# A change to a kernel

A Trainium2 kernel in Tile. Each change is traced through the code before it is run; then its result is given, and at the end why.

## The inputs

From the reference program:

~~~python
D_MODEL = 1024
BATCH = 1
SEQ = 512
DEPTH = 1
MLA_HEADS = 8
MLA_Q_RANK = 256
MLA_KV_RANK = 128
MLA_NOPE = 64
MLA_ROPE = 32
MLA_V = 64
ROPE_THETA = 10000.0
DSA_HEADS = 8
DSA_KV_HEADS = 2
DSA_HEAD_DIM = 64
IDX_HEADS = 8
IDX_DIM = 32
IDX_TOPK_MAX = 256
N_EXPERTS = 32
TOP_K = 4
D_EXPERT = D_MODEL
SWIGLU_ALPHA = 1.702
SWIGLU_LIMIT = 7.0
NORM_EPS = 1e-6
NEG_INF = -1e30
Q_BLOCK = 128
MOE_BLOCK = 128
MIX_WIDTH = MLA_HEADS * MLA_V + DSA_HEADS * DSA_HEAD_DIM
IN_SPLITS = (MLA_Q_RANK, MLA_KV_RANK, MLA_ROPE,
             DSA_HEADS * DSA_HEAD_DIM, DSA_KV_HEADS * DSA_HEAD_DIM, DSA_KV_HEADS * DSA_HEAD_DIM,
             IDX_HEADS * IDX_DIM, IDX_DIM, IDX_HEADS)
IN_WIDTH = sum(IN_SPLITS)
DEPTH_2 = 2
HEAD_DIM = 64
HGRN_WIDTH = D_MODEL // 4
HGRN_HEADS = HGRN_WIDTH // HEAD_DIM
HGRN_CHUNK = 64
FOURIER_WIDTH = D_MODEL // 4
FOURIER_GROUPS = FOURIER_WIDTH // HEAD_DIM
ATTN_WIDTH = D_MODEL // 2
ATTN_HEADS = ATTN_WIDTH // HEAD_DIM
D_FF = 4 * D_MODEL
def setup_inputs(seed=0):
    out = dict(first_inputs(seed))
    for name, value in second_inputs(seed + 1).items():
        if name != "x":
            out[name + "_2"] = value
    return out
def setup_inputs(seed=0):
    import zlib
    import numpy as np
    out = dict(_drawn_inputs(seed))
    spreads = {}
    factors = {'g_post_mix': 8.0,
     'g_pre_ffn': 3.311,
     'g_post_ffn': 8.0,
     'g_q_a': 8.0,
     'g_kv_a': 8.0,
     'b_router': 5.115,
     'b_mlp1': 8.0,
     'b_mlp2': 8.0,
     'attn_norm_w_2': 3.951,
     'hgrn_lower_bounds_2': 4.31,
     'final_norm_w_2': 2.705}
    for name, (base, spread) in spreads.items():
        noise = np.random.default_rng([zlib.crc32(name.encode()), seed]).standard_normal(out[name].shape)
        drawn = base * np.exp(spread * noise) if base else spread * noise
        out[name] = jnp.asarray(drawn.astype(out[name].dtype))
    for name, factor in factors.items():
        out[name] = (out[name] * factor).astype(out[name].dtype)
    return out
~~~

## The kernel

This version passes the check below. Parts that the changes do not touch are left out, as marked.

~~~python
import math
from contextlib import ExitStack
import numpy as np
import concourse.bass as bass
import concourse.tile as tile
from concourse import mybir
from concourse.bass import ds
F32 = mybir.dt.float32
F32R = mybir.dt.float32r
BF = mybir.dt.bfloat16
I32 = mybir.dt.int32
U8 = mybir.dt.uint8
AF = mybir.ActivationFunctionType
OP = mybir.AluOpType
AX = mybir.AxisListType
PSUM = bass.MemoryType.PSUM
DRAM = bass.MemoryType.DRAM
P = 128
S = 512
D = 1024
NT = S // P
KD = D // P
NE = 32
NB = 96
# ... lines 25 to 28 left out
def constants():
# ... lines 30 to 40 left out
    mult = np.zeros(d.shape)
# ... lines 42 to 51 left out
    c["dft"] = np.concatenate([v for g in tabs for v in (g[:P, 0::4], g[:P, 2::4], g[:P, 1::4], g[:P, 3::4],
                                                         g[P:2 * P, 1::4], g[P:2 * P, 3::4])], axis=1)
# ... lines 54 to 61 left out
def bcast_rows(ap, n):
    return bass.AP(tensor=ap.tensor, offset=ap.offset, ap=[[0, P], [1, n]])
class K:
    def __init__(self, tc, A, out, dbg=None, upto=99):
        self.tc, self.nc, self.A, self.out, self.dbg, self.upto = tc, tc.nc, A, out, dbg or {}, upto
# ... lines 67 to 69 left out
    def split(self, hi, lo, src, engine=None):
        nc = self.nc
        nc.scalar.activation(hi, src, AF.Copy)
# ... lines 73 to 78 left out
    def rsqrt_mean(self, pool, ss, n, width):
        DVE = self.nc.vector
# ... lines 81 to 86 left out
        ti = t.bitcast(I32)
        DVE.tensor_single_scalar(ti, a.bitcast(I32), 1, OP.logical_shift_right)
        DVE.tensor_scalar(y.bitcast(I32), ti, -1.0, float(0x5F3759DF), OP.mult, OP.add)
        for _ in range(3):
# ... lines 91 to 100 left out
        return pool.tile([P, 4, 512], F32, name="raw")
    def wload(self, src2d, k0, nk, cols):
        n = sum(c for _, c in cols)
# ... lines 104 to 110 left out
    def wsplit(self, hp, lp, raw, kt=4, engine=None):
        nk, n = raw.shape[1], raw.shape[2]
        h = hp.tile([P, kt, 512], F32R, name="whi")[:, :nk, :n]
# ... lines 114 to 116 left out
    def build(self):
        tc = self.tc
        with ExitStack() as ctx:
            E = ctx.enter_context
            self.cp = E(tc.tile_pool(name="consts", bufs=1))
            self.dr = E(tc.tile_pool(name="dr", bufs=1, space=DRAM))
            self.sm = E(tc.tile_pool(name="small", bufs=2, reuse_waits="tile"))
            self.xs = self.cp.tile([P, NT, D], F32, name="xs")
            self.raw = E(tc.tile_pool(name="rawp", bufs=3, reuse_waits="tile"))
            self.rawx, self.nraw = None, 0
            with tc.tile_pool(name="cq", bufs=1, side="right", reuse_waits="tile") as self.cq:
                with tc.tile_pool(name="ps", bufs=1, space=PSUM) as self.ps:
                    self.first_block()
                self.hip = E(tc.tile_pool(name="hip", bufs=2, reuse_waits="tile"))
                self.lop = E(tc.tile_pool(name="lop", bufs=2, reuse_waits="tile"))
                if self.upto >= 2:
                    with tc.tile_pool(name="psm", bufs=1, space=PSUM) as self.ps:
                        self.moe()
                self.ps = E(tc.tile_pool(name="ps2", bufs=1, space=PSUM))
# ... lines 136 to 138 left out
    def pa(self, name="pa"):
        return self.ps.tile([P, 512], F32, name=name, tag="a", bufs=4)
    def pb(self, name="pb"):
        return self.ps.tile([P, 512], F32, name=name, tag="b", bufs=2)
    def py(self, name="py"):
        return self.ps.tile([P, 512], F32, name=name, tag="y", bufs=2)
    def first_block(self):
        nc, tc, A, cp, cq = self.nc, self.tc, self.A, self.cp, self.cq
        DVE, ACT, PE, POOL = nc.vector, nc.scalar, nc.tensor, nc.gpsimd
# ... lines 148 to 154 left out
        self.bhd = self.dr.tile([64, 2 * D], F32, name="bhd")
        self.gall = cq.tile([P, P], F32, name="gall")
        with tc.tile_pool(name="pjd", bufs=1, reuse_waits="tile") as pjd:
# ... lines 158 to 184 left out
            posi = k1.tile([8, P], I32, name="posi")
            nc.scalar.dma_start(posi[0:4, :], A["positions"].rearrange("a (r p) -> (a r) p", p=P))
            nc.scalar.dma_start(posi[4:8, :], A["positions_2"].rearrange("a (r p) -> (a r) p", p=P))
            posk = k1.tile([P, S], I32, name="posk")
# ... lines 189 to 206 left out
            pc = self.py()
# ... lines 208 to 265 left out
            with tc.tile_pool(name="pr", bufs=1, side="right", reuse_waits="tile") as pr:
                qd = pr.tile([P, 8, S], F32R, name="qd")
                kd = pr.tile([P, 2, 2, S], F32R, name="kd")
                ym = pr.tile([P, NT, S], F32, name="ym")
                dist = pr.tile([P, 1280], F32, name="dist")
                c4 = ExitStack()
                pq = c4.enter_context(tc.tile_pool(name="pq", bufs=1, side="right", reuse_waits="tile"))
                self.latent_inputs(pq, cl)
                self.rope_tables(pq, posi, frq)
                self.constants_on_chip(pq)
# ... lines 276 to 279 left out
                vdT = pq.tile([P, S], F32, name="z", bufs=2)
# ... lines 281 to 285 left out
                def rest():
                    ch = chunk([(KDc, 128)])
                    pt = mtile(ch, 0)
                    for g in range(2):
                        src = pt[64 * g:64 * g + 64, :]
                        same = slice(64 * g, 64 * g + 64)
                        for r0 in (64 * g, 64 - 64 * g):
                            ACT.activation(kd[r0:r0 + 64, g, 0, :], src, AF.Copy)
# ... lines 294 to 298 left out
                    for j in range(4):
                        pt = mtile(ch, j * P)
                        for g in range(2):
                            a, b = slice(64 * g, 64 * g + 64), slice(64 - 64 * g, 128 - 64 * g)
                            ACT.activation(qd[a, 2 * j + g, :], pt[a, :], AF.Copy)
                            DVE.tensor_tensor(qd[b, 2 * j + g, :], pt[a, :], qd[a, 2 * j + g, :].bitcast(F32), OP.subtract)
                        yield
                sel = self.index_scores(pq, qiT, kiT, cl, posk, dist, rest())
# ... lines 307 to 310 left out
                modf = self.attention_m(k1, cl, ym, sel)
# ... lines 312 to 314 left out
    def modrow(self, w, nk=4):
        PE, ACT = self.nc.tensor, self.nc.scalar
        pm = self.pa()
        for g in range(0, KD, nk):
            o = g % 4
            wh, wl = self.wsplit(self.hip, self.lop, w[g // 4][:, o:o + nk, :], nk)
            for k in range(nk):
                for q, ww in enumerate((wh, wl)):
# ... lines 323 to 326 left out
    def constants_on_chip(self, tmp):
        nc, A, cp, cq = self.nc, self.A, self.cp, self.cq
        DVE, POOL = nc.vector, nc.gpsimd
# ... lines 330 to 339 left out
        iot = cq.tile([P, P], I32, name="iot")
# ... lines 341 to 343 left out
        ipt = cq.tile([P, 1], I32, name="ipt")
# ... lines 345 to 349 left out
        self.trb = cq.tile([P, 2, P], BF, name="trb")
        DVE.tensor_copy(self.trb[:, 0, :], trf)
        DVE.memset(self.trb[:, 1, :], 1.0)
        self.iof1 = cq.tile([P, P], F32, name="iof1")
        DVE.tensor_scalar(self.iof1, self.iof, 1.0, None, OP.add)
        self.dmp = cq.tile([P, 2], F32, name="dmp")
        DVE.tensor_scalar(self.dmp[:, 0:1], self.ipf, float(S), None, OP.add)
        DVE.tensor_scalar(self.dmp[:, 1:2], self.dmp[:, 0:1], -1.0, None, OP.mult)
        self.eye2 = cq.tile([P, NE], F32, name="eye2")
        DVE.tensor_tensor(self.eye2, self.ident[:, 0:32], self.ident[:, 32:64], OP.add)
        self.mk = cq.tile([P, NT, NE], BF, name="mk")
        self.rk = cq.tile([P, NT, NE], F32, name="rk")
        self.vals = cq.tile([P, NT, NE, 6], BF, name="vals")
        DVE.memset(self.vals, 1.0)
        DVE.tensor_copy(self.vals[:, :, :, 0:1].rearrange("p t e o -> p (t e o)"), self.ipf.to_broadcast([P, NT * NE]))
        for t in range(NT):
            DVE.memset(self.vals[:, t, :, 1:2], float(t * P))
    def rope_tables(self, tmp, posi, frq):
        nc, cp = self.nc, self.cp
        DVE, ACT, PE = nc.vector, nc.scalar, nc.tensor
# ... lines 370 to 401 left out
    def attend(self, pool, units, scale, pump=None, lag=1):
        nc = self.nc
        DVE, ACT, PE = nc.vector, nc.scalar, nc.tensor
# ... lines 405 to 418 left out
        def stage_b(s):
# ... lines 420 to 422 left out
            ACT.activation(z[:, :n], z[:, :n], AF.Copy, scale=u["l"])
# ... lines 424 to 429 left out
        def stage_c(s):
            us = units[s - 1:s + 1]
            if s // 8 not in grp:
                grp[s // 8] = self.py("yp")
            yp = grp[s // 8]
            j = s % 8 // 2
            nb = us[0]["n"] // P
            for b in range(nb):
                for h, u in enumerate(us):
                    PE.matmul(yp[64 * h:64 * h + 64, j * P:(j + 1) * P], u["value"](b), u["pT"][:, b * P:(b + 1) * P],
                              start=b == 0, stop=b == nb - 1)
# ... lines 441 to 454 left out
    def latent_inputs(self, pq, cl):
        nc, A, sm = self.nc, self.A, self.sm
        DVE, ACT, PE = nc.vector, nc.scalar, nc.tensor
        self.wkv = pq.tile([P, 8, P], F32, name="wkv")
        nc.scalar.dma_start(self.wkv, A["w_kv_b"][0].rearrange("p (h c) -> p h c", h=8))
        ss = sm.tile([P, NT, 2], F32, name="ss2", bufs=1)
        for t in range(NT):
            jk = pq.tile([P, S], F32, name="z", bufs=2)
# ... lines 463 to 465 left out
        self.clT = clT = pq.tile([P, 3, S], F32, name="clT")
# ... lines 467 to 470 left out
        for j in range(3):
# ... lines 472 to 474 left out
            ACT.activation(clT[:, j, :], pt, AF.Copy, scale=self.vT[:, g0 + j:g0 + j + 1])
    def index_scores(self, pq, qiT, kiT, cl, posk, dist, beside):
        nc, sm, caus = self.nc, self.sm, self.caus
        DVE, ACT, PE = nc.vector, nc.scalar, nc.tensor
        woff = [0, 0, 256, 640]
        doff = [0, 128, 384, 768]
        work = pq.tile([P, 1152], F32, name="work")
        def topk():
            for i in range(NT - 1, 0, -1):
                n = (i + 1) * P
                w = work[:, woff[i]:woff[i] + n]
                for _ in range(16):
# ... lines 487 to 496 left out
        sel = topk()
        for i in range(NT - 1, 0, -1):
            n = (i + 1) * P
            acc = work[:, woff[i]:woff[i] + n]
            for h in range(8):
# ... lines 502 to 504 left out
                rl = pq.tile([P, S], F32, name="z", bufs=2)
# ... lines 506 to 510 left out
                if i < NT - 1:
                    next(sel, None)
# ... lines 513 to 517 left out
        for _ in beside:
            pass
        return sel
    def attention_m(self, k1, cl, ym, sel):
        nc, tc, A, cp = self.nc, self.tc, self.A, self.cp
        DVE, ACT, PE = nc.vector, nc.scalar, nc.tensor
# ... lines 524 to 527 left out
        with ExitStack() as c:
# ... lines 529 to 533 left out
            def mods():
# ... lines 535 to 545 left out
                for q, m in enumerate((0, 2, 3)):
# ... lines 547 to 559 left out
            for q, nm in enumerate(("g_post_mix", "g_pre_ffn", "g_post_ffn")):
# ... lines 561 to 577 left out
            cb = self.cos[:, :, 0:16].unsqueeze(2).to_broadcast([P, NT, 9, 16])
            sb = self.sin[:, :, 0:16].unsqueeze(2).to_broadcast([P, NT, 9, 16])
# ... lines 580 to 593 left out
            def prep(h):
                def f():
# ... lines 596 to 601 left out
                    pq = self.pa()
                    for t in range(NT):
                        PE.transpose(pq[:96, t * P:(t + 1) * P], qk[:, t, h, :], ident)
                    ACT.copy(qT[:96, :], pq[:96, :])
                    heads[h] = (qT, kT)
                return f
            for i, h in [(i, 2 * g + q) for g in range(4) for i in range(NT) for q in range(2)]:
                if True:
# ... lines 610 to 613 left out
                    units.append(dict(
# ... lines 615 to 618 left out
            def pump(_):
# ... lines 620 to 622 left out
                next(sel, None)
            self.attend(p2, units, 96.0 ** -0.5, pump)
            for g in (mg, sel):
                for _ in g:
# ... lines 627 to 629 left out
    def attention_d(self, qd, kd, vd, ym, dist, modf):
        nc, tc, A, cp, cq, sm, xs = self.nc, self.tc, self.A, self.cp, self.cq, self.sm, self.xs
        DVE, ACT, PE = nc.vector, nc.scalar, nc.tensor
# ... lines 633 to 635 left out
        trb, mk, rk, vals = self.trb, self.mk, self.rk, self.vals
        with ExitStack() as c:
            pa3, pw3, p3 = [c.enter_context(tc.tile_pool(name=n, bufs=1, reuse_waits="tile")) for n in ("pa3", "pw3", "p3")]
            mods = []
            for q, nm in enumerate(("gt1", "sh2", "sc2")):
# ... lines 641 to 696 left out
            def biases():
                rows = [x.rearrange("e (q n) -> (e q) n", n=512) for x in (A["b_mlp1"][0], self.bhd[0:32, :], self.bhd[32:64, :])]
                for c0 in (0, 256):
                    cs = slice(c0, c0 + 256)
                    b = p3.tile([P, 256], F32, name="bl")
                    bt = p3.tile([P, 256], F32R, name="bt")
                    nc.sync.dma_start(b, rows[0][:, cs])
                    ACT.activation(bt, b, AF.Copy)
                    DVE.tensor_tensor(b, b, bt.bitcast(F32), OP.subtract)
                    nc.sync.dma_start(rows[1][:, cs], bt.bitcast(F32))
                    nc.sync.dma_start(rows[2][:, cs], b)
                    yield
            def beside():
# ... lines 710 to 718 left out
                yield from biases()
# ... lines 720 to 729 left out
                DVE.tensor_tensor(wr, wr, self.mcol[:, 8:16].unsqueeze(2).to_broadcast([P, KD, NE]), OP.mult)
                yield
                for nt, t in enumerate(order):
# ... lines 733 to 736 left out
                for nt, t in enumerate(order):
# ... lines 738 to 749 left out
            def router(t, ss):
                hT = p3.tile([P, KD, P], F32, name="hT")
                pl = self.py()
# ... lines 753 to 768 left out
                DVE.tensor_tensor(mk[:, t, :], lg, mr, OP.is_gt)
                before = order[:order.index(t)]
                pr = self.py()
                for q, u in enumerate(before):
                    PE.matmul(pr[:, :NE], trb[:, 1, :], mk[:, u, :], start=q == 0, stop=False)
                PE.matmul(pr[:, :NE], trb[:, 0, :], mk[:, t, :], start=not before, stop=True)
                DVE.scalar_tensor_tensor(rk[:, t, :], pr[:, :NE], 1.0, mk[:, t, :], OP.add, OP.mult)
# ... lines 776 to 783 left out
                DVE.tensor_tensor(g, g, mk[:, t, :], OP.mult)
                DVE.tensor_reduce(out=n0[:, 1:2], in_=g, axis=AX.X, op=OP.add)
# ... lines 786 to 788 left out
                PE.transpose(pt[:NE, :P], g, ident)
                ACT.copy(self.gall[NE * t:NE * t + NE, :], pt[:NE, :P])
                for q in range(3):
                    v = vals[:, t, :, 3 + q:4 + q].rearrange("p e o -> p (e o)")
                    DVE.tensor_copy(v, g)
                    if q < 2:
                        DVE.tensor_tensor(g, g, v, OP.subtract)
            later, steps = [], [0]
            bg = beside()
            units = []
            for i in order:
                n = (i + 1) * P
                for h in range(8):
                    bt = {}
                    def prep(i=i, h=h, n=n, bt=bt):
                        if h == 0:
                            yd[i] = pa3.tile([P, S], F32, name="yd", bufs=2)
                        b = pa3.tile([P, S], F32, name="bias", bufs=3)
                        nc.gpsimd.tensor_scalar(b[:, :n], dist[:, doff[i]:doff[i] + n], -8.0 * 2.0 ** -(h + 1), None, OP.mult)
                        bt["t"] = b
                    def score(o, h=h, i=i, n=n):
                        for q in range(2):
                            PE.matmul(o[:, :n], qd[:, h, i * P:(i + 1) * P], kd[:, h // 4, q, :n], start=q == 0, stop=q == 1)
                    units.append(dict(
                        n=n, score=score, mask=lambda n=n, bt=bt: bt["t"][:, :n], prep=prep,
                        value=lambda b, h=h: vd[:, b, (h // 4) * 64:(h // 4) * 64 + 64], ev=ACT.copy if i < 2 else DVE.tensor_copy,
                        out=lambda yp, i=i: ACT.copy(yd[i], yp)))
            def pump(n):
                done[0] = n
                steps[0] += 1
                next(bg, None)
                while later and later[0][0] <= steps[0]:
                    later.pop(0)[1]()
            self.attend(pa3, units, 0.125, pump, lag=2)
            for _ in bg:
                pump(32)
            for _, f in later:
                f()
        self.dump("x1a", xs.rearrange("p a b -> p (a b)"))
    def moe(self):
        nc, tc, A, cp, sm = self.nc, self.tc, self.A, self.cp, self.sm
        DVE, ACT, PE, POOL = nc.vector, nc.scalar, nc.tensor, nc.gpsimd
        ident, iof, ipf, trb, dmp, eye2 = self.ident, self.iof, self.ipf, self.trb, self.dmp, self.eye2
        mk, rk, vals = self.mk, self.rk, self.vals
        w1 = A["w_mlp1"][0]
        w2 = A["w_mlp2"][0]
        with ExitStack() as c:
            E = c.enter_context
            self.rawx = E(tc.tile_pool(name="rawy", bufs=2, reuse_waits="tile"))
            hips = [self.hip, self.hip, E(tc.tile_pool(name="hix", bufs=1, reuse_waits="tile"))]
            lops = [self.lop, self.lop, E(tc.tile_pool(name="lox", bufs=1, reuse_waits="tile"))]
            pm = E(tc.tile_pool(name="pm", bufs=1, reuse_waits="tile"))
            def wide_bank(name, banks):
                return self.ps.tile([P, 512 * banks], F32, name=name, tag=name)
            seq = []
            for e in range(NE + 1):
                if e < NE:
                    seq += [(1, e, k) for k in range(KD)]
                if e > 0:
                    seq += [(2, e - 1, k) for k in range(0, KD, 2)]
            raws, sp = {}, {}
            nxt = [0, 0]
            def load_to(i):
                while nxt[0] <= min(i, len(seq) - 1):
                    w, e, k = seq[nxt[0]]
                    v = self.rawtile().rearrange("p a b -> p (a b)")
                    if w == 1:
                        nc.sync.dma_start(v, w1[e][k * P:(k + 1) * P, :])
                    else:
                        nc.sync.dma_start(v.rearrange("p (k n) -> p k n", k=2),
                                          w2[e][k * P:(k + 2) * P, :].rearrange("(k p) n -> p k n", p=P))
                    raws[nxt[0]] = v.rearrange("p (a b) -> p a b", a=4)
                    nxt[0] += 1
            def split_to(i):
                while nxt[1] <= min(i, len(seq) - 1):
                    load_to(nxt[1])
                    sp[nxt[1]] = self.wsplit(hips[nxt[1] % 3], lops[nxt[1] % 3], raws.pop(nxt[1]))
                    nxt[1] += 1
            self.nraw = -1
            load_to(2)
# ... lines 869 to 895 stand in the diff
                pt = columns(src)
                for g in range(2):
                    gs = slice(4 * g, 4 * g + 4)
                    self.split(h[:, gs, :], l[:, gs, :], pt[:, g, :4 * NB].rearrange("p (k n) -> p k n", k=4))
                return h, l
            def columns(src):
                pt = wide_bank("b", 2).rearrange("p (g n) -> p g n", g=2)
                for k in range(KD):
                    PE.transpose(pt[:, k // 4, k % 4 * NB:(k % 4 + 1) * NB], src[:, k * P:(k + 1) * P], ident[:NB, :NB])
                return pt
            def swiglu(ph, act):
                v = ph.rearrange("p (f two) -> p f two", two=2)
                gl = pm.tile([P, D], F32, name="gl")[:NB, :]
                ln = pm.tile([P, D], F32, name="ln")[:NB, :]
                sg = pm.tile([P, D], F32, name="sg")[:NB, :]
                DVE.tensor_scalar(gl, v[:, :, 0], 7.0, None, OP.min)
                ACT.activation(sg, gl, AF.Sigmoid, scale=1.702)
                DVE.tensor_scalar(ln, v[:, :, 1], 7.0, -7.0, OP.min, OP.max)
                yield
                DVE.scalar_tensor_tensor(ln, ln, 1.0, gl, OP.add, OP.mult)
                yield
                DVE.tensor_tensor(act, ln, sg, OP.mult)
# ... lines 918 to 940 stand in the diff
                nn = 4 // kt
                for n in range(nn if sel is not None else 0):
                    PE.matmul(out[:, 512 * n:512 * n + 512], sel, bh[:, 512 * n:512 * n + 512], start=True, stop=False)
                for i in range(KD // kt):
                    split_to(pos + LA)
                    load_to(pos + 5)
                    between(i)
                    wh, wl = sp.pop(pos)
                    for k in range(kt):
                        kk = kt * i + k
                        for q, (x, w) in enumerate(((lh, wh), (lh, wl), (ll, wh))):
                            for n in range(nn):
                                PE.matmul(out[:, 512 * n:512 * n + 512], x[:, kk, :], w[:, nn * k + n, :],
                                          start=sel is None and kk + q == 0, stop=kk == KD - 1 and q == 2)
                    pos += 1
            def further_blocks():
                with tc.For_i(0, self.n_extra, 1) as it:
# ... lines 958 to 963 stand in the diff
                    DVE.tensor_tensor(eq, rk, eob, OP.mult)
                    rme = pm.tile([P, NT], F32, name="rme")
                    DVE.tensor_reduce(out=rme, in_=eq, axis=AX.X, op=OP.add)
                    DVE.tensor_scalar(rme, rme, ex[:, 1:2], 1.0, OP.subtract, OP.subtract)
                    vx = pm.tile([P, NT, 6], BF, name="vx")
                    DVE.tensor_copy(vx, vals[:, :, 0, :])
                    ve = pm.tile([P, NT, NE], F32, name="ve")
                    vr = pm.tile([P, NT, 1], F32, name="vr")
                    for q in range(3):
                        DVE.tensor_tensor(ve, vals[:, :, :, 3 + q:4 + q].rearrange("p t e o -> p t (e o)"), eob, OP.mult)
                        DVE.tensor_reduce(out=vr.rearrange("p t o -> p (t o)"), in_=ve, axis=AX.X, op=OP.add)
                        DVE.tensor_copy(vx[:, :, 3 + q:4 + q], vr)
# ... lines 976 to 982 stand in the diff
                    DVE.tensor_reduce(out=sc1, in_=eoh, axis=AX.X, op=OP.add)
                    DVE.tensor_copy(sel, sc1.to_broadcast([P, NB]))
                    wi = pm.tile([P, KD], F32, name="wi")
                    wii = pm.tile([P, 3, KD], I32, name="wii")
                    for k in range(KD):
                        DVE.tensor_scalar(wi[:, k:k + 1], ipf, float(k * P), None, OP.add)
                    DVE.tensor_scalar(ex[:, 0:1], ex[:, 0:1], float(D), None, OP.mult)
                    DVE.tensor_scalar(wi, wi, ex[:, 0:1], None, OP.add)
                    DVE.tensor_copy(wii[:, 2, :], wi)
                    for h in range(2):
                        DVE.tensor_scalar(wii[:, h, :], wi, 2.0, float(h), OP.mult, OP.add)
                    xT = pm.tile([P, KD, NB], F32, name="xh", bufs=2)
                    act = pm.tile([P, D], F32, name="act", bufs=2)[:NB, :]
                    def tr(src):
                        pt = columns(src)
                        for g in range(2):
# ... lines 999 to 1005 stand in the diff
                                POOL.indirect_dma_start(out=w, out_offset=None, in_=wrows,
                                                        in_offset=bass.IndirectOffsetOnAxis(ap=wii[:, cols[c], k:k + 1], axis=0))
                                for n in range(2):
                                    PE.matmul(outs[2 * c + n], xT[:, k, :], w[:, 512 * n:512 * n + 512], start=not bias and k == 0, stop=k == KD - 1)
                    def banks(t, n):
                        return [t[:, 512 * j:512 * j + 512] for j in range(n)]
                    tr(xg)
                    ph = wide_bank("ph", 4)[:NB, :]
                    dense(banks(ph, 4), w1.rearrange("e k (h n) -> (e k h) n", h=2), (0, 1), True)
                    for _ in swiglu(ph, act):
                        pass
                    tr(act)
                    py = wide_bank("py", 2)[:NB, :]
                    dense(banks(py, 2), w2.rearrange("e k n -> (e k) n"), (2,), False)
                    yo = pm.tile([NB, D], F32, name="yo", bufs=2)
                    ACT.activation(yo, py, AF.Copy, scale=gate)
# ... lines 1022 to 1027 stand in the diff
                if e < NE:
                    s = st[e]
                    s["act"] = pm.tile([P, D], F32, name="act", bufs=2)[:NB, :]
                    ph = wide_bank("ph", 4)[:NB, :]
                    def between(i):
# ... lines 1033 to 1041 stand in the diff
                    glu = swiglu(ph, s["act"])
                    next(glu)
                if e > 0:
                    if e == NE:
                        st[e - 1]["aT"] = transposed(st[e - 1]["act"], "a", 1)
                    s = st.pop(e - 1)
# ... lines 1048 to 1053 stand in the diff
                        row = pm.tile([NB, 1], F32, name="row")
                        DVE.tensor_copy(row, s["isc"])
                        back = pm.tile([NB, NT, P], F32R, name="back")
                        for t in range(NT):
                            DVE.tensor_scalar(back[:, t, :], iof[:NB, :], float(t * P), row, OP.add, OP.is_equal)
                    gemm(py, s["aT"][0], s["aT"][1], None, 2, lambda i: next(glu, None))
                    if e == NE:
                        yh = pm.tile([NB, D], F32R, name="yh")
                        yl = pm.tile([NB, D], F32R, name="yl")
                        ACT.activation(yh, py, AF.Copy, scale=s["gate"])
                        DVE.scalar_tensor_tensor(yl, py, s["gate"], yh.bitcast(F32), OP.mult, OP.subtract)
                    else:
                        ACT.activation(yo, py, AF.Copy, scale=s["gate"])
                        POOL.indirect_dma_start(out=self.acc[:, :], out_offset=bass.IndirectOffsetOnAxis(ap=s["isc"][:, :1], axis=0),
                                                in_=yo, in_offset=None, compute_op=OP.add)
                for _ in glu:
                    pass
            ph, pt, py = wide_bank("ph", 4), wide_bank("b", 2), wide_bank("py", 2)
            tot = [ph[:, 0:D], ph[:, D:2 * D], pt, py]
            for t0 in (0, 2):
                for t in (t0, t0 + 1):
                    for h in range(2):
                        hs = slice(512 * h, 512 * h + 512)
                        i = PE.matmul(tot[t][:, hs], self.gall[NE * t:NE * t + NE, :], b2[NE * t:NE * t + NE, hs], start=True, stop=False)
                        if t0:
                            tc.keep_in_program_order(i)
                for t in (t0, t0 + 1):
                    for h in range(2):
                        hs = slice(512 * h, 512 * h + 512)
                        i = PE.matmul(tot[t][:, hs], ident, sums[t][:, hs], start=False, stop=False)
                        if t0:
                            tc.keep_in_program_order(i)
                for t in (t0, t0 + 1):
                    for h in range(2):
                        hs = slice(512 * h, 512 * h + 512)
                        for y in (yh, yl):
                            i = PE.matmul(tot[t][:, hs], back[:, t, :], y[:, hs], start=False, stop=y is yl)
                            if t0:
                                tc.keep_in_program_order(i)
            for t0 in (0, 2):
                ss = sm.tile([P, 2], F32, name="s4", bufs=2)
                for j in range(2):
                    jk = pm.tile([P, D], F32, name="sg")
                    ACT.activation(jk, tot[t0 + j], AF.Square, accum_out=ss[:, j:j + 1])
                    i = DVE.tensor_tensor(sums[t0 + j], tot[t0 + j], self.g2, OP.mult)
                    if t0:
                        tc.keep_in_program_order(i)
                rs = self.rsqrt_mean(sm, ss, D, 2)
                for j in range(2):
                    x = self.xs[:, t0 + j, :]
                    DVE.scalar_tensor_tensor(x, sums[t0 + j], rs[:, j:j + 1], x, OP.mult, OP.add)
    def moe_norm(self):
        tc = self.tc
        self.rawx = None
        self.hqc = tc.tile_pool(name="hq", bufs=1, reuse_waits="tile")
        self.hq = self.hqc.__enter__()
        with tc.tile_pool(name="n0", bufs=1, reuse_waits="tile") as n0:
            h, norm = self.normed(n0, None, 2)
            with tc.high_priority(offset=40):
                norm.pair(0)
            norm.pair(2)
        self.dump("x1", self.xs.rearrange("p a b -> p (a b)"))
        return h
    def count_extra(self, pm, cnt):
        nc = self.nc
        DVE = nc.vector
        NX = S * TOPK // NB
        NJ = -(-S // NB) - 1
        th = pm.tile([P, NJ], F32, name="th")
        DVE.tensor_scalar(th, self.iof[:, 0:NJ], 1.0, float(NB), OP.add, OP.mult)
        gt = pm.tile([P, NE, NJ], F32, name="gt")
        DVE.tensor_tensor(gt, cnt.unsqueeze(2).to_broadcast([P, NE, NJ]), th.unsqueeze(1).to_broadcast([P, NE, NJ]), OP.is_gt)
        tot = pm.tile([P, 1], F32, name="tot")
        DVE.tensor_reduce(out=tot, in_=gt.rearrange("p e j -> p (e j)"), axis=AX.X, op=OP.add)
        nx = pm.tile([1, 1], I32, name="nx")
        DVE.tensor_copy(nx, tot[0:1, :])
        nb = pm.tile([P, NE], F32, name="nb")
        DVE.tensor_reduce(out=nb, in_=gt, axis=AX.X, op=OP.add)
        self.n_extra = nc.values_load(nx[0:1, 0:1], min_val=0, max_val=NX,
                                      skip_runtime_bounds_check_because="512 tokens times 4 choices fill at most 21 blocks of 96")
        return nb
    def extra_table(self, pm, nb, iof):
        DVE = self.nc.vector
        NX = S * TOPK // NB
        cum = [pm.tile([P, NE], F32, name=f"cum{j}") for j in range(2)]
        DVE.tensor_copy(cum[0], nb)
# ... lines 1140 to 1145 left out
        le = pm.tile([P, D], F32, name="sg")[:, :NX * NE].rearrange("p (x e) -> p x e", e=NE)
        xr = iof[:, 0:NX].unsqueeze(2).to_broadcast([P, NX, NE])
        DVE.tensor_tensor(le, ends.unsqueeze(1).to_broadcast([P, NX, NE]), xr, OP.is_le)
        self.xtab = pm.tile([P, NX, 2], F32, name="xtab")
        ex = pm.tile([P, NX], F32, name="exs")
        DVE.tensor_reduce(out=ex, in_=le, axis=AX.X, op=OP.add)
        DVE.tensor_copy(self.xtab[:, :, 0:1].rearrange("p x o -> p (x o)"), ex)
        DVE.tensor_tensor(le, le, nb.unsqueeze(1).to_broadcast([P, NX, NE]), OP.mult)
        DVE.tensor_reduce(out=ex, in_=le, axis=AX.X, op=OP.add)
# ... lines 1155 to 1163 left out
    def lower_bounds(self, kq):
        nc = self.nc
        DVE, ACT = nc.vector, nc.scalar
# ... lines 1167 to 1176 left out
        DVE.tensor_tensor(e, e, mx.unsqueeze(1).to_broadcast([P, 2, 4]), OP.mult)
# ... lines 1178 to 1181 left out
    def normed(self, pool, w, bufs=1):
        nc, sm, xs = self.nc, self.sm, self.xs
        DVE, ACT, PE = nc.vector, nc.scalar, nc.tensor
# ... lines 1185 to 1210 left out
        def pair(t0):
            ss = sm.tile([P, 2], F32, name="s4", bufs=2)
            js = [pool.tile([P, D], F32, name="xn", bufs=bufs) for _ in range(2)]
# ... lines 1214 to 1226 left out
        hip, lop = pools or (self.hip, self.lop)
        raw = view(self.rawtile())
        self.nc.sync.dma_start(raw, src[r0 * P:(r0 + nk) * P, c0:c0 + n].rearrange("(k p) n -> p k n", p=P))
        h = view(hip.tile([P, 4, 512], F32R, name="whi"))
# ... lines 1231 to 1257 left out
    def cols_mm(self, ah, al, src, pieces, halves=1):
        ws = [self.wide(src, 0, c0, 256, KD) for c0, _ in pieces]
        pts = [[self.pa() for _ in range(2)] for _ in pieces]
        n = S // halves
        for hf in range(halves):
            ns = slice(hf * n, hf * n + n)
            for (wh, wl), pp, (_, done) in zip(ws, pts, pieces):
# ... lines 1265 to 1270 left out
    def add_rows(self, c0, after=None):
        DVE, xs = self.nc.vector, self.xs
# ... lines 1273 to 1278 left out
    def mixers(self, layer, hh, hl):
        nc, tc, A, cp, sm = self.nc, self.tc, self.A, self.cp, self.sm
        DVE, ACT, PE = nc.vector, nc.scalar, nc.tensor
# ... lines 1282 to 1284 left out
        with ExitStack() as c0_:
# ... lines 1286 to 1291 left out
            with tc.tile_pool(name="hg", bufs=1, reuse_waits="tile") as hg:
# ... lines 1293 to 1296 left out
    def project(self, layer, hg, hh, hl, win, qcT, kd, vc, gs, uu):
        nc = self.nc
        DVE, ACT, PE = nc.vector, nc.scalar, nc.tensor
# ... lines 1300 to 1305 left out
        def tick(q):
            for _ in range(2 if q else 7):
                next(bg, None)
        def gate(dst):
# ... lines 1310 to 1315 left out
        def silu_q(j, pt):
            sg = hg.tile([P, D], F32, name="pt", bufs=2)[:, :S]
            ACT.activation(sg, pt, AF.Sigmoid)
            DVE.tensor_tensor(qa[:, j, :], pt, sg, OP.mult)
        def rope(dst):
            def done(t, pt):
                pt = pt.rearrange("p (g f) -> p g f", f=32)
                cb = self.cos[:, t, 16:48].unsqueeze(1).to_broadcast([P, 16, 32])
                sb = self.sin[:, t, 16:48].unsqueeze(1).to_broadcast([P, 16, 32])
# ... lines 1325 to 1331 left out
                pq = self.pb()
                for j in range(4):
                    PE.transpose(pq[:, j * P:(j + 1) * P], ab[:, j * P:(j + 1) * P], ident)
                dst(slice(t * P, (t + 1) * P), pq.rearrange("p (j n) -> p j n", j=4))
# ... lines 1336 to 1338 left out
        def keys(ts_, src):
            for h in range(2):
                a, b = slice(64 * h, 64 * h + 64), slice(64 - 64 * h, 128 - 64 * h)
                ACT.activation(kd[a, :, h, ts_], src[a], AF.Copy)
                DVE.tensor_tensor(kd[b, :, h, ts_], src[a], kd[a, :, h, ts_].bitcast(F32), OP.subtract)
        def gate_u(t, pt):
            ACT.copy(uu[:, t, :], pt[:, 256:512])
            sg = hg.tile([P, D], F32, name="pt", bufs=2)[:, :256]
            ACT.activation(sg, pt[:, :256], AF.Sigmoid)
            DVE.tensor_tensor(gs[:, t, :], pt[:, :256], sg, OP.mult)
        def value(t, pt):
            ACT.copy(vc[:, t, :], pt)
        self.cols_mm(hh, hl, win, [(0, silu_q), (512, gate(ff))], 2)
        self.cols_mm(hh, hl, win, [(768, gate(fb))])
# ... lines 1353 to 1363 left out
        for _ in bg:
            pass
    def mix_attention(self, layer, wout, qcT, kd, vc, gs, uu, ctx):
        nc, tc, A, xs = self.nc, self.tc, self.A, self.xs
        DVE, ACT, PE, POOL = nc.vector, nc.scalar, nc.tensor, nc.gpsimd
        ident = self.ident
        pb = ctx.enter_context(tc.tile_pool(name="pb3", bufs=1, reuse_waits="tile"))
# ... lines 1371 to 1437 left out
        def query(i, g):
            q = qs[i, g] = pb.tile([P, 2, 2, 2, P], F32R, name=f"qs{g}")
            for h in range(2):
                a, b = slice(64 * h, 64 * h + 64), slice(64 - 64 * h, 128 - 64 * h)
                src = qcT[a, 2 * g:2 * g + 2, i * P:(i + 1) * P]
                for r in (a, b):
                    ACT.activation(q[r, 0, :, h, :], src, AF.Copy)
# ... lines 1445 to 1447 left out
        for i in range(NT):
            for hd in range(8):
# ... lines 1450 to 1460 left out
                units.append(dict(n=S, score=score, mask=lambda i=i: dil[:, (3 - i) * P:(3 - i) * P + S], prep=prep,
# ... lines 1462 to 1468 left out
        for _ in bg:
            pass
        return h
    def hgrn(self, pool, qa, ff, fb, vi, gs):
        nc, sm = self.nc, self.sm
        DVE, ACT, PE = nc.vector, nc.scalar, nc.tensor
        ss = sm.tile([P, 8], F32, name="hss", bufs=1)
        for j in range(2):
# ... lines 1477 to 1479 left out
            sf = pool.tile([P, S], F32, name="sf")
# ... lines 1481 to 1489 left out
            def blocks(qq, kk, mask):
                pts = [self.py("hg") for _ in range(2)]
# ... lines 1492 to 1494 left out
                for h in range(2):
                    base = am[:, h]
                    dst = bass.AP(tensor=base.tensor, offset=base.offset, ap=[base.ap[0], [S + P, NT], [1, P]])
# ... lines 1498 to 1500 left out
                    else:
                        DVE.copy_predicated(out=dst, mask=mask.unsqueeze(1).to_broadcast([P, NT, P]), data=src)
# ... lines 1503 to 1508 left out
            while m < S:
# ... lines 1510 to 1517 left out
                else:
                    DVE.tensor_tensor(v(kk, m)[:, :, 0, :], v(kf, m)[:, :, 0, :], v(sf, m)[:, :, 0, :], OP.mult)
                    DVE.tensor_tensor(v(kk, m)[:, :, 1, :], v(kb, m)[:, :, 1, :], v(sb, m)[:, :, 1, :], OP.mult)
                yield
                if 2 * m < S:
                    def edge(t, half, pos):
                        e = v(t, m)[:, :, half, (m - 1 if pos else 0):(m if pos else 1)]
                        return e.to_broadcast([P, S // (2 * m), m])
                    if m == 1:
                        DVE.tensor_copy(v(sf, m)[:, :, 0, :], v(f_, m)[:, :, 1, :])
                        DVE.memset(v(sf, m)[:, :, 1, :], 1.0)
                        DVE.tensor_copy(v(sb, m)[:, :, 1, :], v(b_, m)[:, :, 0, :])
                        DVE.memset(v(sb, m)[:, :, 0, :], 1.0)
                    else:
                        DVE.tensor_tensor(v(sf, m)[:, :, 0, :], v(sf, m)[:, :, 0, :], edge(f_, 1, 1), OP.mult)
# ... lines 1533 to 1539 left out
                else:
# ... lines 1541 to 1544 left out
                    for group in groups:
                        pts = [self.py("hg") for _ in range(2)]
                        for n, (s, t0) in enumerate(group):
                            for h in range(2):
                                PE.matmul(pts[h][:, n * m:(n + 1) * m], head(kk, h, s * P, P), head(qq, h, t0 * P, m), start=True, stop=True)
                        for h in range(2):
                            for n in range(0, len(group), 2):
                                (s, t0), (s1, t1) = group[n:n + 2]
                                base = am[:, h, s, t0 * P:t0 * P + m]
                                dst = bass.AP(tensor=base.tensor, offset=base.offset,
# ... lines 1555 to 1559 left out
            py = self.py("ho")
            for t in range(NT):
                for h in range(2):
                    c0 = j * P + h * 64
                    o = py[:, t * P + h * 64:t * P + h * 64 + 64]
# ... lines 1565 to 1568 left out
            ACT.activation(sq, py, AF.Square)
            DVE.tensor_reduce(out=ss, in_=sq.rearrange("p (a c) -> p a c", c=64), axis=AX.X, op=OP.add)
            rs = self.rsqrt_mean(sm, ss, 64, 8)
            yield
            DVE.tensor_tensor(sq.rearrange("p (a c) -> p a c", c=64), py.rearrange("p (a c) -> p a c", c=64),
                              rs.unsqueeze(2).to_broadcast([P, 8, 64]), OP.mult)
# ... lines 1575 to 1577 left out
    def mlp(self, layer, hh, hl):
        nc, tc, A, sm, xs = self.nc, self.tc, self.A, self.sm, self.xs
        DVE, ACT, PE = nc.vector, nc.scalar, nc.tensor
        up, down = A["w_up_2"][layer], A["w_down_2"][layer]
        with ExitStack() as c:
            E = c.enter_context
# ... lines 1584 to 1598 left out
            for b in range(4):
# ... lines 1600 to 1609 left out
                ps = [(1024 * b + 256 * q, done(q)) for q in range(4)]
                if b == 0:
                    self.cols_mm(hh, hl, up, ps[:2], 2)
                    ps = ps[2:]
                for p in ps:
# ... lines 1615 to 1619 left out
INS = ["x", "c", "positions", "w_ada", "b_ada", "g_pre_mix", "g_post_mix", "g_pre_ffn", "g_post_ffn", "w_in", "g_q_a",
       "g_kv_a", "w_q_b", "w_kv_b", "w_o", "w_router", "b_router", "w_mlp1", "b_mlp1", "w_mlp2", "b_mlp2", "positions_2",
# ... lines 1622 to 1641 left out
~~~

## The check

Each version is built for the chip and then run in the instruction-level simulator with its race detector on. The run must end, and the outputs must be finite and agree with the reference within bounds. A version can fail by a data race, a semaphore race, a deadlock, NaN or inf, wrong values, a read of memory that it has not written, or a refusal by the build. The simulator fills memory that was never written with NaN and refuses most reads of bytes that still belong to an earlier tile. Tile gives a tile its slot at its first write; tiles of one tag take their slots in the order in which the code first writes them, while other ready work may be reordered; a deadlock over slots is found when the kernel is built.

## Change 1, to the kernel above

~~~diff
--- before.py
+++ after.py
@@ -869,27 +869,33 @@
             def slots(oh, vcol):
                 pq = wide_bank("b", 2)
                 for t in range(NT):
-                    PE.matmul(pq[:NB, 0:6], oh[:, t, :], vcol(t), start=t == 0, stop=t == NT - 1)
+                    PE.matmul(pq[:NB, 0:3], oh[:, t, :], vcol(t)[:, 0:3], start=t == 0, stop=t == NT - 1)
                 ig = pm.tile([NB, 1], I32, name="ig", bufs=3)
-                f = pm.tile([NB, 6], F32, name="sf", bufs=2)
-                DVE.tensor_copy(f, pq[:NB, 0:6])
-                isc = pm.tile([NB, 1], I32, name="isc", bufs=5)
-                gate = pm.tile([NB, 1], F32, name="gate", bufs=5)
+                f = pm.tile([NB, 3], F32, name="sf", bufs=2)
+                DVE.tensor_copy(f, pq[:NB, 0:3])
                 DVE.tensor_tensor(ig, f[:, 0:1], f[:, 1:2], OP.add)
-                DVE.tensor_reduce(out=gate, in_=f[:, 3:6], axis=AX.X, op=OP.add)
-                DVE.tensor_scalar(f[:, 2:3], f[:, 2:3], dmp[:NB, 1:2], dmp[:NB, 0:1], OP.mult, OP.add)
-                DVE.scalar_tensor_tensor(isc, f[:, 0:1], f[:, 1:2], f[:, 2:3], OP.add, OP.add)
                 xg = pm.tile([P, D], F32, name="xg", bufs=2)[:NB, :]
                 POOL.indirect_dma_start(out=xg, out_offset=None, in_=self.h2d[:, :],
                                         in_offset=bass.IndirectOffsetOnAxis(ap=ig[:, :1], axis=0))
-                return xg, isc, gate
+                isc = pm.tile([NB, 1], I32, name="isc", bufs=5)
+                gate = pm.tile([NB, 1], F32, name="gate", bufs=5)
+                DVE.tensor_scalar(f[:, 2:3], f[:, 2:3], dmp[:NB, 1:2], dmp[:NB, 0:1], OP.mult, OP.add)
+                DVE.scalar_tensor_tensor(isc, f[:, 0:1], f[:, 1:2], f[:, 2:3], OP.add, OP.add)
+                def gates():
+                    for t in range(NT):
+                        PE.matmul(pq[:NB, 512:515], oh[:, t, :], vcol(t)[:, 3:6], start=t == 0, stop=t == NT - 1)
+                    DVE.tensor_reduce(out=gate, in_=pq[:NB, 512:515], axis=AX.X, op=OP.add)
+                return xg, isc, gate, gates
             def index(e):
                 oh = pm.tile([P, NT, NB], BF, name="oh", bufs=2)
                 DVE.tensor_tensor(oh, self.iof1[:, :NB].unsqueeze(1).to_broadcast([P, NT, NB]),
                                   rk[:, :, e:e + 1].to_broadcast([P, NT, NB]), OP.is_equal)
+                r = slots(oh, lambda t: vals[:, t, e, :])
                 sel = pm.tile([P, NB], F32R, name="sel", bufs=4)
                 ACT.activation(sel, eye2[:, e:e + 1].to_broadcast([P, NB]), AF.Copy)
-                return slots(oh, lambda t: vals[:, t, e, :]) + (sel,)
+                if e:
+                    r[3]()
+                return r + (sel,)
             def transposed(src, hname, nb):
                 h = pm.tile([P, KD, NB], F32R, name=hname + "h", bufs=nb)
                 l = pm.tile([P, KD, NB], F32R, name=hname + "l", bufs=nb)
@@ -918,23 +924,22 @@
             st = {}
             LA = 2
             eq = pm.tile([P, NT, NE], F32, name="eq")
+            with tc.high_priority(offset=60):
+                pr = self.ps.tile([P, 512], F32, name="py", tag="py")
+                for t in range(NT):
+                    PE.matmul(pr[:, :NE], trb[:, 1, :], mk[:, t, :], start=t == 0, stop=t == NT - 1)
+                st[0] = dict(zip(("xg", "isc", "gate", "gates", "sel"), index(0)))
+                cnt = pm.tile([P, NE], F32, name="cnt")
+                DVE.tensor_copy(cnt, pr[:, :NE])
+                nb = self.count_extra(pm, cnt)
             bh = pm.tile([P, 2 * D], F32R, name="bh")
-            bls = [pm.tile([P, D], F32, name="act", bufs=2) for _ in range(2)]
-            for j, bl in enumerate(bls):
-                nc.scalar.dma_start(bl[0:64, :], self.bhd[:, D * j:D * j + D])
-            b2 = pm.tile([P, D], F32, name="b2")
-            for t in range(NT):
-                nc.scalar.dma_start(b2[NE * t:NE * t + NE, :], A["b_mlp2"][0])
-            ACT.activation(bh[64:P, :], eye2[64:P, 0:1].to_broadcast([64, 2 * D]), AF.Copy)
-            for j, bl in enumerate(bls):
-                ACT.activation(bh[0:64, D * j:D * j + D], bl[0:64, :], AF.Copy)
-            st[0] = dict(zip(("xg", "isc", "gate", "sel"), index(0)))
-            pr = wide_bank("b", 2)
-            for t in range(NT):
-                PE.matmul(pr[:, :NE], trb[:, 1, :], mk[:, t, :], start=t == 0, stop=t == NT - 1)
-            cnt = pm.tile([P, NE], F32, name="cnt")
-            DVE.tensor_copy(cnt, pr[:, :NE])
-            nb = self.count_extra(pm, cnt)
+            def biases():
+                bls = [pm.tile([P, D], F32, name="act", bufs=2) for _ in range(2)]
+                for j, bl in enumerate(bls):
+                    nc.scalar.dma_start(bl[0:64, :], self.bhd[:, D * j:D * j + D])
+                ACT.activation(bh[64:P, :], eye2[64:P, 0:1].to_broadcast([64, 2 * D]), AF.Copy)
+                for j, bl in enumerate(bls):
+                    ACT.activation(bh[0:64, D * j:D * j + D], bl[0:64, :], AF.Copy)
             pos = 0
             def gemm(out, lh, ll, sel, kt, between):
                 nonlocal pos
@@ -958,6 +963,9 @@
                     self.extra_table(pm, nb, iof)
                     ex = pm.tile([P, 2], F32, name="ex")
                     DVE.tensor_copy(ex, self.xtab[:, ds(it, 1), :].rearrange("p a b -> p (a b)"))
+                    bx = [pm.tile([P, D], F32, name=n)[:NE, :] for n in ("ln", "sg")]
+                    for j in range(2):
+                        nc.scalar.dma_start(bx[j], A["b_mlp1"][0][:, D * j:D * j + D])
                     eoh = pm.tile([P, NE], F32, name="eoh")
                     DVE.tensor_scalar(eoh, iof[:, 0:NE], ex[:, 0:1], None, OP.is_equal)
                     eob = eoh.unsqueeze(1).to_broadcast([P, NT, NE])
@@ -976,7 +984,8 @@
                     oh = pm.tile([P, NT, NB], BF, name="oh", bufs=2)
                     DVE.tensor_tensor(oh, iof[:, :NB].unsqueeze(1).to_broadcast([P, NT, NB]),
                                       rme.unsqueeze(2).to_broadcast([P, NT, NB]), OP.is_equal)
-                    xg, isc, gate = slots(oh, lambda t: vx[:, t, :])
+                    xg, isc, gate, gates = slots(oh, lambda t: vx[:, t, :])
+                    gates()
                     sel = pm.tile([P, NB], F32, name="selx")
                     sc1 = pm.tile([P, 1], F32, name="sc1")
                     DVE.tensor_tensor(eoh, eoh, eye2, OP.mult)
@@ -999,7 +1008,7 @@
                             DVE.tensor_copy(xT[:, 4 * g:4 * g + 4, :], pt[:, g, :4 * NB].rearrange("p (k n) -> p k n", k=4))
                     def dense(outs, wrows, cols, bias):
                         for n, o in enumerate(outs if bias else ()):
-                            PE.matmul(o, sel, bh[:, 512 * n:512 * n + 512].bitcast(F32), start=True, stop=False)
+                            PE.matmul(o, sel[:NE, :], bx[n // 2][:, 512 * (n % 2):512 * (n % 2) + 512], start=True, stop=False)
                         for k in range(KD):
                             for c in range(len(outs) // 2):
                                 w = pm.tile([P, D], F32, name="gl")
@@ -1022,6 +1031,8 @@
                     POOL.indirect_dma_start(out=self.acc[:, :], out_offset=bass.IndirectOffsetOnAxis(ap=isc[:, :1], axis=0),
                                             in_=yo, in_offset=None, compute_op=OP.add)
             further_blocks()
+            biases()
+            st[0]["gates"]()
             st[0]["x"] = transposed(st[0]["xg"], "x", 2)
             glu = iter(())
             for e in range(NE + 1):
@@ -1033,9 +1044,9 @@
                         if i == 2 and e > 0:
                             st[e - 1]["aT"] = transposed(st[e - 1]["act"], "a", 1)
                         if i == 0 and e == 0:
-                            st[1] = dict(zip(("xg", "isc", "gate", "sel"), index(1)))
+                            st[1] = dict(zip(("xg", "isc", "gate", "gates", "sel"), index(1)))
                         if i == 4 and e + 2 < NE:
-                            st[e + 2] = dict(zip(("xg", "isc", "gate", "sel"), index(e + 2)))
+                            st[e + 2] = dict(zip(("xg", "isc", "gate", "gates", "sel"), index(e + 2)))
                         if i == 6 and e + 1 < NE:
                             st[e + 1]["x"] = transposed(st[e + 1]["xg"], "x", 2)
                     gemm(ph, s["x"][0], s["x"][1], s["sel"], 1, between)
@@ -1048,6 +1059,9 @@
                     yo = pm.tile([NB, D], F32, name="yo", bufs=2)
                     py = wide_bank("py", 2)[:NB, :]
                     if e == NE:
+                        b2 = pm.tile([P, D], F32, name="b2")
+                        for t in range(NT):
+                            nc.sync.dma_start(b2[NE * t:NE * t + NE, :], A["b_mlp2"][0])
                         sums = [pm.tile([P, D], F32, name=n, bufs=b) for n, b in (("xg", 2), ("xg", 2), ("gl", 1), ("ln", 1))]
                         for t in range(NT):
                             nc.sync.dma_start(sums[t], self.acc[t * P:(t + 1) * P, :])
~~~

### Trace

1. The diff, hunk by hunk.
   - `slots`: the matmul now writes columns 0:3 of `pq` (tag `b`, two banks). `f` (`sf`) narrows to 3 columns. The gather is issued earlier. The gate sum becomes a closure `gates` that writes `pq[:NB, 512:515]` and reduces it into `gate`. A fourth item is returned.
   - `index`: `slots` runs before `sel` is made. `r[3]()` runs only `if e`.
   - Setup: a high-priority region holds `pr` (tag `py`, one bank wide), `index(0)`, `cnt` and `count_extra`. The fill of `bh` moves into `biases()`, and the `b2` load leaves.
   - `further_blocks`: `bx` (tags `ln`, `sg`) is loaded from `b_mlp1`; `slots` is followed by `gates()`; `dense` takes `sel[:NE, :]` and `bx`.
   - After `further_blocks()`: `biases()` and then `st[0]["gates"]()`.
   - The `zip` keys gain `gates`. `b2` is loaded in the `e == NE` branch.

2. PSUM inventory. `wide_bank` passes `tag=name` and no `bufs`, and the pool is `tc.tile_pool(name="psm", bufs=1, space=PSUM)`. The tags are `ph` (4 banks), `b` (2 banks) and `py` (2 banks). The new `pr` is `self.ps.tile([P, 512], F32, name="py", tag="py")`, which shares the `py` slot, sized to the larger tile. The total is 8 banks of 2 KiB, the whole of PSUM as the Trainium skill's PSUM page gives it. Each tag therefore has exactly one slot.

3. Are the two column ranges of `pq` safe against each other? Columns 0:3 lie in the tile's first bank, and column 512 times 4 bytes is 2048, the start of its second. The PSUM page says `first_mm` clears bits over the whole bank containing its output and only that bank, so the gate group's `start=t == 0` does not touch the index group. Each group is 4 matmuls, t = 0 to 3, with start at 0 and stop at 3. The reduce reads 3 fp32 columns of PSUM on VectorE with one PSUM input, which is legal. This closes for a single `slots` call.

4. `slots` values. `f[:, 0:1]`, `f[:, 1:2]` and `f[:, 2:3]` are written by `DVE.tensor_copy(f, pq[:NB, 0:3])`. `ig` is written before the gather. `isc` takes column 2 after its scale by `dmp`. The gate sum over columns 3 to 5 is the same sum as before, only taken from PSUM. Values agree.

5. How long does each `pq` live? For e = 1, `index(1)` calls `slots`, which writes columns 0:3, then `r[3]()` writes and reduces columns 512:515 straight away. The next `b` tile is made later, by `transposed`. So the last access of `pq` precedes the next `b` tile. For a middle e such as 10, and for e = 31, the same holds: `index(e + 2)` at i == 4 ends before `transposed` at i == 6.

6. For e = 0, `if e:` is false, so the closure stays unused inside `index(0)`. It is kept in `st[0]["gates"]` and called at `st[0]["gates"]()`, which stands after `further_blocks()` and `biases()`. Does any other `b` tile get its first write between those two points?

7. The code between. `pr` uses tag `py`, so it makes no claim. `count_extra` uses only SBUF. `further_blocks()` traces its body whatever `self.n_extra` is at run time: `with tc.For_i(0, self.n_extra, 1) as it:`. In it stands `xg, isc, gate, gates = slots(oh, lambda t: vx[:, t, :])`, whose first line is `pq = wide_bank("b", 2)`, and whose first matmul writes `pq[:NB, 0:3]`. Then `tr(xg)` and `tr(act)` call `columns`, each with another `wide_bank("b", 2)`. So three `b` tiles are first written inside the loop body.

8. Following the slot. The single `b` slot is given to the `pq` of `index(0)` at its first matmul. It can be released only after all its accessors, and these include the 4 gate matmuls and the reduce of `st[0]["gates"]()`. The loop's `pq` needs that slot at its first write. Tiles of one tag are first written in code order, so the loop's tile is next in line and no second slot exists.

9. Can the scheduler escape by moving the deferred gate matmuls ahead of the loop? They need only `oh`, `vals` and `pq`, all ready. However, they are traced after the `For_i` block, whose body is a dynamic loop with its own back edge and barriers, so straight-line work after it is not merged in front. The high-priority region covers `index(0)` but not the call of `gates`, which is outside the `with`. Nothing in the printed lines carries that call across the loop. So the loop waits for a release that follows the loop: a cycle over the `b` slot. It does not depend on the trip count, since the cycle is in what is built.

10. `oh` has `bufs=2`: the `oh` of `index(0)` is held by the deferred closure as well, and the loop takes one more, so 2 of 2. No extra cycle there. `gate` and `isc` with `bufs=5` hold one from e = 0 and one in the loop.

11. `bx`. `ln` and `sg` are `[P, D]` tiles cut to 32 rows, loaded by DMA from `b_mlp1` as `[32, 1024]` halves. `extra_table` uses tag `sg` earlier in the body and ends its reads there; `swiglu` takes `ln` and `sg` after the bias matmuls. Lifetimes nest. `sel[:NE, :]`: `eye2` sums identity columns 0:32 and 32:64, so rows 0 to 31 give one 1 at the chosen expert. Bias column 512·n for n = 0..3 maps to `bx[n // 2]` at 0 or 512. Correct, fp32 against fp32.

12. `bh` and `b2`. `bh` is written by `biases()` before `gemm` at e = 0 reads it, and its `act` tiles come after the loop's one. `b2` is written by four row blocks in the `e == NE` branch before `tot` reads it. Both reads have a writer.

13. Weighing. Arithmetic, operands and bias tables hold. The deferred `gates` of expert 0 keeps the only `b` slot across a loop that must take it three times. That is met on every schedule, while building, before any value exists. The forecast is a slot deadlock.

Verdict before the run: it deadlocks (chance of passing: 4 in 100).

### Result

The version deadlocked.

~~~text
DeadlockException: Deadlock detected!
Tile whi_4181 (needed by I-4183, InstActivation from kernel.py::72) is waiting for a slot of tag 'whi' (without tag= or offset=, a tile's tag is its name) of pool 'hip' (bufs=2); all of that tag's slots are held by whi_4125, whi_4129.
Tile whi_4217 (needed by I-4219, InstActivation from kernel.py::72) is waiting for a slot of tag 'whi' (without tag= or offset=, a tile's tag is its name) of pool 'hix' (bufs=1); all of that tag's slots are held by whi_4133.
Tile raw_4221 (needed by I-4222, InstDMACopy from kernel.py::856) is waiting for a slot of tag 'raw' (without tag= or offset=, a tile's tag is its name) of pool 'rawy' (bufs=2); all of that tag's slots are held by raw_4137, raw_4139.
Tile sel_4766 (needed by I-4767, InstActivation from kernel.py::895) is waiting for a slot of tag 'sel' (without tag= or offset=, a tile's tag is its name) of pool 'pm' (bufs=4); all of that tag's slots are held by sel_3779, sel_4162, sel_4260, sel_4474.
Tile b_3863 (needed by I-3801, BassTileLoopBlock from kernel.py::962) is waiting for a slot of tag 'b' (without tag= or offset=, a tile's tag is its name) of pool 'psm' (bufs=1); all of that tag's slots are held by b_3762.
Tile raw_4283 (needed by I-4284, InstDMACopy from kernel.py::856) is waiting for a slot of tag 'raw' (without tag= or offset=, a tile's tag is its name) of pool 'rawp' (bufs=3); all of that tag's slots are held by raw_4141, raw_4185, raw_4203.
If the tiles on a line above must be live at the same time, raise bufs= for their tag or give some of them another tag.
  line 1652, in kernel: with tile.TileContext(nc) as tc:
~~~

## Why change 1 failed

Another version passed the same check. Against the failing version:

~~~diff
--- before.py
+++ after.py
@@ -881,7 +881,7 @@
                 gate = pm.tile([NB, 1], F32, name="gate", bufs=5)
                 DVE.tensor_scalar(f[:, 2:3], f[:, 2:3], dmp[:NB, 1:2], dmp[:NB, 0:1], OP.mult, OP.add)
                 DVE.scalar_tensor_tensor(isc, f[:, 0:1], f[:, 1:2], f[:, 2:3], OP.add, OP.add)
-                def gates():
+                def gates(pq=pq):
                     for t in range(NT):
                         PE.matmul(pq[:NB, 512:515], oh[:, t, :], vcol(t)[:, 3:6], start=t == 0, stop=t == NT - 1)
                     DVE.tensor_reduce(out=gate, in_=pq[:NB, 512:515], axis=AX.X, op=OP.add)
@@ -924,7 +924,7 @@
             st = {}
             LA = 2
             eq = pm.tile([P, NT, NE], F32, name="eq")
-            with tc.high_priority(offset=60):
+            with tc.high_priority(offset=0):
                 pr = self.ps.tile([P, 512], F32, name="py", tag="py")
                 for t in range(NT):
                     PE.matmul(pr[:, :NE], trb[:, 1, :], mk[:, t, :], start=t == 0, stop=t == NT - 1)
@@ -1032,7 +1032,7 @@
                                             in_=yo, in_offset=None, compute_op=OP.add)
             further_blocks()
             biases()
-            st[0]["gates"]()
+            st[0]["gates"](wide_bank("b", 2))
             st[0]["x"] = transposed(st[0]["xg"], "x", 2)
             glu = iter(())
             for e in range(NE + 1):
~~~

Tag `b` has one slot: `wide_bank` passes no `bufs`, and the pool has `bufs=1`. In `index(0)`, `if e:` is false, so the `pq` taken by `slots` stays live until `st[0]["gates"]()`, which stands after `further_blocks()`. The loop body takes `b` again, in `slots`, `tr(xg)` and `tr(act)`. The message names the pair: `b_3863`, needed by the `BassTileLoopBlock`, waits while `b_3762`, expert 0's `pq` (the only `b` tile that this part of the code makes before the loop), holds the tag. The deferred reduce is what would release it.

Why that reduce could not simply go first is likely tag order: it makes the first write of expert 0's `gate`, and the loop's own `gate` is written earlier in the code. By the stated Tile rule, tiles of one tag are first written in code order. The message does not list `gate`. The `whi`, `raw` and `sel` lines likely follow from the stalled loop.

The deciding rule, one slot held until the tile's last access, comes from the code and the message. `st[0]["gates"](wide_bank("b", 2))` with `gates(pq=pq)` ends the first tile's life at the copy into `f`, which cures the cycle. The `offset=0` edit alone is not run. The kernel before change 1 finished all six columns inside `slots`, so its `pq` was dead before the loop.

On a chip. The build stops while the instructions are being ordered, so no program exists and nothing reaches a chip.

The trace in hindsight. Steps 6 to 8 decided it: one `b` slot, a deferred last access and three `b` tiles in the loop.

Step 5 is false for e = 1 in "The next `b` tile is made later, by `transposed`": at e == 0 the next one is taken by `slots` in `index(2)`, at i == 4. Its conclusion stands, because `index(1)` has finished with its `pq` by then.

Step 9 is false in "straight-line work after it is not merged in front": tag `sel` is used only by `index`, and it has four holders while the loop waits, so three of them come from calls after the loop. That step guessed at the builder.

Step 10 is false in "hold one from e = 0" for `gate`: expert 0's `gate` gets its first write in the deferred reduce, so before the loop it holds none. That overlooked order is the likely reason why the reduce stayed behind.

Step 11's claim that `extra_table` "ends its reads there" rested partly on left-out lines.

To carry over. When a closure defers the last use of a single-slot tile, list every tile of that tag first written before the call, loop bodies included. Check also whether the deferred write is the first write of another tile whose tag is used in between.
